# A change to a kernel

A Trainium2 kernel in Tile. Each change is traced through the code before it is run; then its result is given, and at the end why.

## The inputs

From the reference program:

~~~python
D_MODEL = 1024
BATCH = 1
SEQ = 1024
DEPTH = 2
DEC_BATCH = 8
DEC_SEQ = 16
PAST_LEN = 256
CHUNK = 64
N_A_LAYERS = max(1, DEPTH // 2)
N_B_LAYERS = DEPTH - N_A_LAYERS
HEAD_DIM = 64
FOX_HEADS = D_MODEL // HEAD_DIM
SWA_Q_HEADS = D_MODEL // HEAD_DIM
SWA_KV_HEADS = SWA_Q_HEADS // 4
SWA_GROUP = SWA_Q_HEADS // SWA_KV_HEADS
WINDOW = 128
WIN_CHUNKS = WINDOW // CHUNK
Q_BLOCK = 128
D_FF = -(-(8 * D_MODEL) // (3 * 256)) * 256
PLE_DIM = 256
EPS = 1e-6
SCALE = HEAD_DIM ** -0.5
kernel_name = 'yoco_fox_swa_sink_streaming_step'
_drawn_inputs = setup_inputs
def setup_inputs(seed: int = 0) -> dict:
    key = jax.random.key(seed)
    it = iter(jax.random.split(key, 40))
    f32 = jnp.float32
    D = D_MODEL
    def nrm(shape, scale=1.0):
        return jax.random.normal(next(it), shape, f32) * scale
    def gain(shape):
        return 1.0 + 0.02 * nrm(shape)
    swa_buf = min(WINDOW, PAST_LEN)
    return {
        'x_prompt': nrm((BATCH, SEQ, D)),
        'x_sample': nrm((DEC_BATCH, DEC_SEQ, D)),
        'cache_fox_k': nrm((N_A_LAYERS, DEC_BATCH, PAST_LEN, FOX_HEADS, HEAD_DIM)),
        'cache_fox_v': nrm((N_A_LAYERS, DEC_BATCH, PAST_LEN, FOX_HEADS, HEAD_DIM)),
        'cache_fox_logf': jax.nn.log_sigmoid(4.0 + nrm((N_A_LAYERS, DEC_BATCH, PAST_LEN, FOX_HEADS))),
        'cache_swa_k': nrm((DEC_BATCH, swa_buf, SWA_KV_HEADS, HEAD_DIM)),
        'cache_swa_v': nrm((DEC_BATCH, swa_buf, SWA_KV_HEADS, HEAD_DIM)),
        'p_prompt': nrm((DEPTH, BATCH, SEQ, PLE_DIM)),
        'p_sample': nrm((DEPTH, DEC_BATCH, DEC_SEQ, PLE_DIM)),
        'norm_mix_pre': gain((DEPTH, D)),
        'norm_mix_post': gain((DEPTH, D)),
        'norm_ffn_pre': gain((DEPTH, D)),
        'norm_ffn_post': gain((DEPTH, D)),
        'fox_w_in': nrm((N_A_LAYERS, D, 3 * FOX_HEADS * HEAD_DIM + FOX_HEADS), D ** -0.5),
        'fox_b_f': jnp.linspace(1.0, 6.0, FOX_HEADS, dtype=f32)[None, :] + 0.01 * nrm((N_A_LAYERS, FOX_HEADS)),
        'fox_w_out': nrm((N_A_LAYERS, FOX_HEADS * HEAD_DIM, D), (FOX_HEADS * HEAD_DIM) ** -0.5),
        'swa_w_q': nrm((N_B_LAYERS, D, SWA_Q_HEADS * HEAD_DIM), D ** -0.5),
        'swa_sinks': nrm((N_B_LAYERS, SWA_Q_HEADS), 0.5),
        'swa_w_out': nrm((N_B_LAYERS, SWA_Q_HEADS * HEAD_DIM, D), (SWA_Q_HEADS * HEAD_DIM) ** -0.5),
        'kv_norm': gain((D,)),
        'swa_w_kv': nrm((D, 2 * SWA_KV_HEADS * HEAD_DIM), D ** -0.5),
        'ffn_w_gate': nrm((DEPTH, D, D_FF), D ** -0.5),
        'ffn_w_up': nrm((DEPTH, D, D_FF), D ** -0.5),
        'ffn_w_down': nrm((DEPTH, D_FF, D), D_FF ** -0.5),
        'ple_norm': gain((DEPTH, D)),
        'ple_w_gate': nrm((DEPTH, D, D), D ** -0.5),
        'ple_b_gate': nrm((DEPTH, D), 0.02),
        'ple_w_proj': nrm((DEPTH, PLE_DIM, D), PLE_DIM ** -0.5),
    }
def setup_inputs(seed=0):
    import zlib
    import numpy as np
    out = dict(_drawn_inputs(seed))
    spreads = {}
    factors = {'norm_ffn_pre': 2.679,
     'norm_ffn_post': 3.822,
     'swa_sinks': 48.658,
     'kv_norm': 23.084,
     'ple_norm': 200.0,
     'ple_b_gate': 200.0}
    for name, (base, spread) in spreads.items():
        noise = np.random.default_rng([zlib.crc32(name.encode()), seed]).standard_normal(out[name].shape)
        drawn = base * np.exp(spread * noise) if base else spread * noise
        out[name] = __import__('jax').numpy.asarray(drawn.astype(out[name].dtype))
    for name, factor in factors.items():
        out[name] = (out[name] * factor).astype(out[name].dtype)
    return out
~~~

## The kernel

This version passes the check below. Parts that the changes do not touch are left out, as marked.

~~~python
from contextlib import ExitStack
import numpy as np
import concourse.bass as bass
import concourse.tile as tile
from concourse import mybir
from concourse._compat import with_exitstack
F32 = mybir.dt.float32
F32R = mybir.dt.float32r
I32 = mybir.dt.int32
AF = mybir.ActivationFunctionType
ALU = mybir.AluOpType
MULT, ADD, SUB, MIN = ALU.mult, ALU.add, ALU.subtract, ALU.min
P = 128
D = 1024
KT = 8
SEQ = 1024
T = 1152
C = 384
NC3 = 3
H = 16
HD = 64
NB = 8
FFT = 22
BIG = 1e30
EPS = 1e-6
# ... lines 26 to 31 stand in the diff
def tile_kernel(ctx: ExitStack, tc: tile.TileContext, i, o, upto=99):
    nc = tc.nc
    PSUM = bass.MemoryType.PSUM
    cp = ctx.enter_context(tc.tile_pool(name="cp", bufs=1))
    dr = ctx.enter_context(tc.tile_pool(name="dr", bufs=1, space=bass.MemoryType.DRAM))
    wp = ctx.enter_context(tc.tile_pool(name="wp", bufs=6))
    ap_ = ctx.enter_context(tc.tile_pool(name="ap", bufs=9))
    def const(name, shape):
# ... lines 40 to 50 stand in the diff
    pp_d = dr.tile([2, D, T], F32, name="pp_d")
    h_d = dr.tile([D, T], F32, name="h_d")
    q2_d = dr.tile([D, T], F32, name="q2_d")
# ... lines 54 to 61 stand in the diff
    def round_r(eng, out, in_):
        if eng == "a":
            nc.scalar.copy(out, in_)
        elif eng == "v":
            nc.vector.tensor_copy(out, in_)
        else:
            nc.gpsimd.tensor_scalar(out, in_, 1.0, 1.0, op0=MULT, op1=MULT)
    def low_part(out, x, hi):
        nc.vector.tensor_tensor(out, x, hi.bitcast(F32), SUB)
    class Weights:
        def __init__(self, specs, eng="a", ahead=2, gain=None):
            self.specs, self.eng, self.ahead, self.gain = specs, eng, ahead, gain
            self.done = []
        def load(self, k):
            src, gain = self.specs[k]
            n = src.shape[-1]
            raw = wp.tile([P, 1024], F32, name="wraw", tag="wraw", bufs=2)
            nc.sync.dma_start(raw[:, :n], src)
            if gain is not None:
                k0, nk = gain[1], gain[2]
                r3 = raw[:, :n].rearrange("p (k c) -> p k c", k=nk)
                g = gains[:, gain[0], k0:k0 + nk].unsqueeze(2).to_broadcast([P, nk, n // nk])
                nc.vector.tensor_tensor(r3, r3, g, MULT)
            hi = wp.tile([P, 1024], F32R, name="whi", tag="whi")
            lo = wp.tile([P, 1024], F32R, name="wlo", tag="wlo")
            round_r(self.eng, hi[:, :n], raw[:, :n])
            low_part(lo[:, :n], raw[:, :n], hi[:, :n])
            self.done.append((hi, lo))
        def get(self, k):
            while len(self.done) < min(len(self.specs), k + 1 + self.ahead):
                self.load(len(self.done))
            return self.done[k]
    def units(ap, gain=None):
        return [(ap[u], None if gain is None else (gain[0], *gain[1](u))) for u in range(ap.shape[0])]
    def mm3(ps, w, a, first, last):
        nc.tensor.matmul(ps, w[0], a[0], start=first, stop=False)
        nc.tensor.matmul(ps, w[0], a[1], start=False, stop=False)
        nc.tensor.matmul(ps, w[1], a[0], start=False, stop=last)
    def feat(ps, unit, a, nk=KT):
        hi = unit[0].rearrange("p (k c) -> p k c", c=P)
        lo = unit[1].rearrange("p (k c) -> p k c", c=P)
        for k in range(nk):
            mm3(ps, (hi[:, k, :], lo[:, k, :]), (a[0][:, k, :], a[1][:, k, :]),
                k == 0, k == nk - 1)
    def stats(src):
        acc = tp.tile([P, C], F32, name="acc", tag="acc", bufs=1)
        for k in range(KT):
            if k == 0:
                nc.scalar.activation(acc, src[:, k, :], AF.Square)
                continue
            sq = tp.tile([P, C], F32, name="sq", tag="sq", bufs=2)
# ... lines 113 to 118 stand in the diff
                             start=True, stop=True)
        v = tp.tile([R3, P], F32, name="rv", tag="rv", bufs=2)
        t = tp.tile([R3, P], F32, name="rt", tag="rt", bufs=2)
        y = tp.tile([R3, P], F32, name="ry", tag="ry", bufs=2)
        nc.vector.tensor_scalar(v, ps[:R3, :P], 1.0 / D, EPS, op0=MULT, op1=ADD)
        nc.vector.tensor_scalar(t.bitcast(I32), v.bitcast(I32), 1, None, op0=ALU.logical_shift_right)
        nc.vector.tensor_scalar(y.bitcast(I32), t.bitcast(I32), -1.0, RSQRT_MAGIC, op0=MULT, op1=ADD)
        for _ in range(3):
# ... lines 127 to 132 stand in the diff
                             start=j == 0, stop=j == 2)
        r = tp.tile([P, C], F32, name="rr", tag="rr", bufs=2)
        nc.scalar.copy(r, pr[:, :C])
        return r
    def normed(src, r, g):
        hi, lo = act_slot(F32R, "ahi"), act_slot(F32R, "alo")
        for k in range(KT):
            tmp = tp.tile([P, C], F32, name="tmp", tag="tmp", bufs=2)
            if g is None:
                nc.vector.tensor_tensor(tmp, src[:, k, :], r, MULT)
            else:
                nc.vector.scalar_tensor_tensor(tmp, src[:, k, :], gains[:, g, k:k + 1], r, MULT, MULT)
            round_r("a", hi[:, k, :], tmp)
            low_part(lo[:, k, :], tmp, hi[:, k, :])
        return hi, lo
# ... lines 148 to 158 left out
    def fm(dram, c):
        return dram[:, c * C:(c + 1) * C].rearrange("(k p) t -> p k t", p=P)
    def residual(y, r, g, hsrc, c):
        hv = fm(hsrc, c)
        for k in range(KT):
            st = tp.tile([P, C], F32, name="st", tag="st", bufs=2)
# ... lines 165 to 179 stand in the diff
        xt = act_slot(F32, "x")
        for k in range(0, KT, 2):
            dmaq[(k // 2) % 2].dma_start(xt[:, k:k + 2, :], fm(xT, c)[:, k:k + 2, :])
        return xt
    def ple_project(l, pw, c):
        praw, w2 = pw
        cs = slice(c * C, (c + 1) * C)
        phl = tp.tile([P, 2, 2, C], F32R, name="phl", tag="phl")
        round_r("a", phl[:, 0], praw[:, :, cs])
        low_part(phl[:, 1], praw[:, :, cs], phl[:, 0])
        for f in range(KT):
            fs = slice(f * P, (f + 1) * P)
            ps = psmm.tile([P, 512], F32, name="ps", tag="mm")
            for k, w in enumerate(w2):
                mm3(ps[:, :C], (w[0][:, fs], w[1][:, fs]), (phl[:, 0, k], phl[:, 1, k]),
                    k == 0, k == 1)
# ... lines 196 to 213 stand in the diff
    Wv = Weights(units(i["w_va"]) + units(i["w_vb"]) + units(i["w_vc"]))
# ... lines 215 to 220 stand in the diff
            for k in range(KT):
                if us[k // 2] is None:
                    us[k // 2] = Wv.get(4 * piece + k // 2)
                hi, lo = us[k // 2]
                ws = slice((k % 2) * n, (k % 2 + 1) * n)
                nc.tensor.matmul(ps[:, :n], ahi[:, k, ts], hi[:, ws], start=k == 0, stop=False)
                nc.tensor.matmul(ps[:, :n], ahi[:, k, ts], lo[:, ws], start=False, stop=False)
                nc.tensor.matmul(ps[:, :n], alo[:, k, ts], hi[:, ws], start=False, stop=k == KT - 1)
            ev = tp.tile([P, C], F32, name="ev", tag="ev", bufs=4)
# ... lines 230 to 234 left out
        if piece == 0:
# ... lines 236 to 245 left out
            nc.vector.tensor_tensor(s_, s_, e_, MULT)
            nc.vector.tensor_tensor(t_, s_, s_, MULT)
            nc.vector.tensor_scalar(e_, t_, 2.0 / 17, None, op0=MULT)
            for n_ in (15, 13, 11, 9, 7, 5, 3):
                nc.vector.scalar_tensor_tensor(e_, e_, 2.0 / n_, t_, ADD, MULT)
# ... lines 251 to 256 stand in the diff
            for half in range(2):
                ps = psmm.tile([P, 512], F32, name="ps", tag="mm")
                lo_t, hi_t = half * 512, half * 512 + 512
                blks = [j for j in range(NB) if j * P < hi_t]
                for j in blks:
                    t0 = max(lo_t, j * P)
# ... lines 263 to 273 left out
            nc.vector.tensor_tensor(nlf, lf[:, 8, :].unsqueeze(1).to_broadcast([P, 8, H]),
                                    bd.unsqueeze(2).to_broadcast([P, 8, H]), MULT)
            ps = psmm.tile([P, 512], F32, name="ps", tag="mm")
            nc.tensor.matmul(ps[:, :272], clf[:, 0, :], tri[:, :272], start=True, stop=False)
            nc.tensor.matmul(ps[:, 128:272], clf[:, 1, :], tri[:, :144], start=False, stop=False)
            nc.tensor.matmul(ps[:, 256:272], nlf.rearrange("p b h -> p (b h)"), tri16, start=False, stop=True)
# ... lines 280 to 301 stand in the diff
    pT = ph.enter_context(tc.tile_pool(name="pT", bufs=2, space=PSUM))
    pV = ph.enter_context(tc.tile_pool(name="pV", bufs=1, space=PSUM))
    cmask = tp.tile([P, P], F32, name="cmask", tag="cmask")
    nc.sync.dma_start(cmask, i["cmask"])
    oc = [act_slot(F32, "oc") for _ in range(NC3)]
    def split_dup(src_rows, name):
        raw = wp.tile([P, SEQ], F32, name=name, tag="wraw", bufs=2)
# ... lines 309 to 338 left out
            vn = tp.tile([16, 512], F32, name="vn", tag="vn", bufs=1)
            nc.sync.dma_start(vn, v_o[SEQ + b * 16:SEQ + (b + 1) * 16, g * 512:(g + 1) * 512])
            kc = tp.tile([P, 4, 256], F32, name="kc", tag="kc", bufs=1)
            nc.sync.dma_start(kc, i["ckT"][b, g * 512:(g + 1) * 512, :].rearrange("(k p) t -> p k t", p=P))
            vc = tp.tile([P, 2, 512], F32, name="vc", tag="vc", bufs=1)
# ... lines 344 to 382 left out
    def prep(hp):
        aux = ap_.tile([P, 3, SEQ], F32, name="aux", tag="act")
        vp = aux[:, 2, :].rearrange("p (j c) -> p j c", c=P)
        nc.sync.dma_start(vp, v_o[:SEQ, hp * P:(hp + 1) * P].rearrange("(j p) c -> p j c", p=P))
        st, FB, FD = [], [], []
        for e in range(2):
            h = 2 * hp + e
            rows = slice(h * HD, (h + 1) * HD)
            s = ap_.tile([P, 3, SEQ], F32R, name="qk", tag="act")
            raw = split_dup(q_d[rows, :SEQ], "qraw")
            round_r("p", s[:, 0, :], raw)
            nc.vector.tensor_tensor(s[HD:, 0, :], raw[HD:, :], s[HD:, 0, :].bitcast(F32), SUB)
            raw = split_dup(kT_o[rows, :SEQ], "kraw")
            round_r("p", s[:, 1, :], raw)
            low_part(s[:, 2, :], raw, s[:, 1, :])
            st.append(s)
            fb = tp.tile([P, SEQ], F32, name="FB", tag="FB", bufs=4)
            nc.sync.dma_start(fb, f_d[h:h + 1, :].to_broadcast([P, SEQ]))
            fd = aux[:, e, :].rearrange("p (j k) -> p j k", k=P)
            nc.gpsimd.tensor_tensor(fd, fb.rearrange("p (j k) -> p j k", k=P),
                                    cmask.unsqueeze(1).to_broadcast([P, NB, P]), ADD)
# ... lines 404 to 410 stand in the diff
            nxt = prep(hp + 1)
        for m in range(4):
            PT = []
            for e in range(2):
                s = st[e]
                pt_sb = [wp.tile([P, 4, 256], F32, name="PT", tag="wlo") for _ in range(1 + m // 2)]
                PT.append(pt_sb)
                for qi in range(2):
                    qb = 2 * m + qi
                    nk = (qb + 1) * P
                    tt = wp.tile([P, SEQ], F32, name="tt", tag="whi")
                    mn = None
                    for k0 in range(0, nk, 512):
                        w = min(512, nk - k0)
                        ps = pS.tile([P, 512], F32, name="S", tag="S")
                        wm = max(w, 256)
                        for part in (1, 2):
                            nc.tensor.matmul(ps[:, :wm], s[:, 0, qb * P:(qb + 1) * P], s[:, part, k0:k0 + wm],
                                             start=part == 1, stop=part == 2)
                        last = k0 + w == nk
# ... lines 431 to 437 left out
                            mo = tp.tile([P, 1], F32, name="mn", tag="mn", bufs=8)
# ... lines 439 to 448 left out
                        pt = pT.tile([P, 512], F32, name="pT", tag="T")
# ... lines 450 to 457 left out
            pv = pV.tile([P, 512], F32, name="pV", tag="V")
# ... lines 459 to 476 left out
    def layer_tail(l, oc):
        nonlocal tp, psmm, psst
        ph = ExitStack()
        tp = ph.enter_context(tc.tile_pool(name=f"tpt{l}", bufs=1))
        psmm = ph.enter_context(tc.tile_pool(name=f"mmt{l}", bufs=6, space=PSUM))
        psst = ph.enter_context(tc.tile_pool(name=f"stt{l}", bufs=2, space=PSUM))
        hprev = xT if l == 0 else h_d
        def split_o(c):
            hi, lo = act_slot(F32R, "ohi"), act_slot(F32R, "olo")
            for k in range(KT):
                round_r("a", hi[:, k, :], oc[c][:, k, :])
# ... lines 488 to 499 stand in the diff
        def out_body(f, c, w, last):
            if mix[c] is None:
                mix[c] = act_slot(F32, "mix")
# ... lines 503 to 515 stand in the diff
                specs += [(i["w_gate"][l, f], None), (i["w_up"][l, f], None)]
            specs += [(i["w_down"][l, f], None) for f in (2 * g, 2 * g + 1)]
        W = Weights(specs, ahead=1)
        NG = FFT // 2
        y = [None] * NC3
        b = [None] * NC3
        for g in range(NG):
            u0 = 6 * g
# ... lines 524 to 534 stand in the diff
                hi = tp.tile([P, C], F32R, name="hhi", tag="hhi", bufs=6)
                lo = tp.tile([P, C], F32R, name="hlo", tag="hlo", bufs=6)
                with tc.high_priority(offset=HP):
                    nc.vector.tensor_tensor(hf, sil, pu[:, :C], MULT)
# ... lines 539 to 544 stand in the diff
                wd = [W.get(u0 + 4), W.get(u0 + 5)]
                for f in range(KT):
                    fs = slice(f * P, (f + 1) * P)
                    ps = psmm.tile([P, 512], F32, name="pd", tag="mm")
                    for fi in range(2):
                        mm3(ps[:, :C], (wd[fi][0][:, fs], wd[fi][1][:, fs]), hid[fi, c], fi == 0, fi == 1)
                    if g == 0:
                        nc.scalar.copy(y[c][:, f, :], ps[:, :C])
# ... lines 553 to 567 stand in the diff
                for fi, c in order:
                    gu(fi, c)
                for c in range(NC3):
                    down(c)
        def ple_body(f, c, w, last):
            fs, cs = slice(f * P, (f + 1) * P), slice(c * C, (c + 1) * C)
# ... lines 574 to 579 stand in the diff
            nc.vector.tensor_tensor(gt, gt, pp, MULT)
# ... lines 581 to 611 stand in the diff
            for e in range(2):
                kd = tp.tile([P, C], F32, name="kd", tag="hlo", bufs=6)
                er = slice(e * HD, (e + 1) * HD)
                nc.scalar.copy(kd[:HD, :], ps[er, :C])
                nc.vector.tensor_copy(kd[HD:, :], ps[er, :C])
                kv = 2 * u + e
                round_r("a", Ks[c][:, kv, 0, :], kd)
                low_part(Ks[c][:, kv, 1, :], kd, Ks[c][:, kv, 0, :])
        for blk in range(3):
            ts = slice(blk * P, (blk + 1) * P)
            ps = psmm.tile([P, 512], F32, name="ps", tag="mm")
            for k in range(KT):
                hi, lo = W.get(2 + k // 4)
                ws = slice((k % 4) * 256, (k % 4 + 1) * 256)
# ... lines 626 to 647 stand in the diff
    nc.vector.tensor_scalar(nsk, sk, -1.0, None, op0=MULT)
    skr = tp.tile([P, 2], F32, name="skr", tag="skr")
    nc.sync.dma_start(skr, i["sink_rows"])
    nskr = tp.tile([P, 2], F32, name="nskr", tag="nskr")
    nc.vector.tensor_scalar(nskr, skr, -1.0, None, op0=MULT)
    hm = tp.tile([P, P], F32, name="hm", tag="hm")
    nc.sync.dma_start(hm, i["hm"])
    sel = tp.tile([P, 64], F32, name="sel", tag="sel")
# ... lines 656 to 745 stand in the diff
        nc.vector.memset(z, 0.0)
# ... lines 747 to 753 stand in the diff
        nc.sync.dma_start(zf[:HD, :, 0:16], q2v[:HD, :, bt])
        nc.sync.dma_start(zf[HD:, :, 16:32], q2v[HD:, :, bt])
        kc = tp.tile([P, 2, 144], F32, name="kc", tag="kc", bufs=2)
        nc.sync.dma_start(kc[:, :, :128], i["sckT"][b].rearrange("(u p) t -> p u t", p=P))
        nc.sync.dma_start(kc[:, :, 128:], k2v[:, :, bt])
        vc = tp.tile([P, 256], F32, name="vc", tag="vc", bufs=2)
        nc.sync.dma_start(vc, i["scvf"][b])
        vn = tp.tile([16, 256], F32, name="vn", tag="vn", bufs=2)
        nc.sync.dma_start(vn, sv_o[SEQ + b * 16:SEQ + (b + 1) * 16, :])
# ... lines 763 to 773 stand in the diff
            pts = tp.tile([P, 256], F32, name="pts", tag="pts", bufs=2)
            nc.vector.tensor_copy(pts[:, :P], pt[:, :P])
            nc.scalar.copy(pts[:16, P:256], pt[:16, P:256])
            pv = pV.tile([P, 512], F32, name="sV", tag="V")
# ... lines 778 to 783 stand in the diff
            nc.sync.dma_start(fm(yT, c), oc[c])
        return
    ph, _ = layer_tail(1, oc)
    ph.close()
# ... lines 788 to 856 left out
    yT, kT, v, lf, skT, sv = (np.asarray(g[n]) for n in ("yT", "kT", "v", "logf", "skT", "sv"))
    y = yT.T
    k = kT.T
    sk = skT.T
# ... lines 861 to 884 left out
~~~

## The check

Each version is built for the chip and then run in the instruction-level simulator with its race detector on. The run must end, and the outputs must be finite and agree with the reference within bounds. A version can fail by a data race, a semaphore race, a deadlock, NaN or inf, wrong values, a read of memory that it has not written, or a refusal by the build. The simulator fills memory that was never written with NaN and refuses most reads of bytes that still belong to an earlier tile. Tile gives a tile its slot at its first write; tiles of one tag take their slots in the order in which the code first writes them, while other ready work may be reordered; a deadlock over slots is found when the kernel is built.

## Change 1, to the kernel above

~~~diff
--- before.py
+++ after.py
@@ -26,6 +26,8 @@
 RSQRT_MAGIC = float(0x5F3759DF)
 ROUND_MAGIC = 12582912.0
 HP = 1000
+SERPENT = [0, 1, 2, 3, 4, 5, 6, 7, 1, 0, 6, 7]
+SERPENT_AT = [[0, 1, 2, 3, 4, 5, 6, 7], [9, 8, 2, 3, 4, 5, 6, 7], [9, 8, 2, 3, 4, 5, 10, 11]]
 (G_MIX0, G_MIX1, G_POST0, G_POST1, G_FFN0, G_FFN1, G_FPOST0, G_FPOST1,
  G_PLE0, G_PLE1, G_KV, B_PLE0, B_PLE1) = range(13)
 @with_exitstack
@@ -40,11 +42,8 @@
         t = cp.tile(shape, F32, name=name, tag=name)
         nc.sync.dma_start(t, i[name])
         return t
-    gains = const("gains", [P, 13, KT])
-    ident = const("ident", [P, P])
     ones = cp.tile([P, P], F32, name="ones", tag="ones")
     nc.vector.memset(ones, 1.0)
-    row32 = const("row32", [P, 3, P])
     q_d = dr.tile([D, T], F32, name="q_d")
     f_d = dr.tile([H, SEQ], F32, name="f_d")
     fs_d = dr.tile([P, 272], F32, name="fs_d")
@@ -54,8 +53,6 @@
     xT, yT = i["xT"], o["yT"]
     kT_o, v_o, logf_o = o["kT"], o["v"], o["logf"]
     skT_o, sv_o = o["skT"], o["sv"]
-    nc.sync.dma_start(o["sck"], i["swa_ck"])
-    nc.sync.dma_start(o["scv"], i["swa_cv"])
     dmaq = [nc.sync, nc.scalar]
     def act_slot(dt, name):
         return ap_.tile([P, KT, C], dt, name=name, tag="act")
@@ -113,6 +110,7 @@
             nc.scalar.activation(sq, src[:, k, :], AF.Square)
             nc.vector.tensor_tensor(acc, acc, sq, ADD)
         R3 = 3 * 32
+        yield
         ps = psst.tile([P, 512], F32, name="pstat", tag="st")
         for j in range(3):
             nc.tensor.matmul(ps[32 * j:32 * j + 32, :P], ones[:, :32], acc[:, j * P:(j + 1) * P],
@@ -127,6 +125,7 @@
             nc.vector.tensor_tensor(t, y, y, MULT)
             nc.vector.scalar_tensor_tensor(t, t, -0.5, v, MULT, MULT)
             nc.vector.scalar_tensor_tensor(y, t, 1.5, y, ADD, MULT)
+        yield
         pr = psst.tile([P, 512], F32, name="prms", tag="st")
         for j in range(3):
             nc.tensor.matmul(pr[:, j * P:(j + 1) * P], row32[:R3, j, :], y,
@@ -165,15 +164,30 @@
             nc.sync.dma_start(st, hv[:, k, :])
             nc.vector.scalar_tensor_tensor(y[:, k, :], y[:, k, :], gains[:, g, k:k + 1], r, MULT, MULT)
             nc.vector.tensor_tensor(y[:, k, :], y[:, k, :], st, ADD)
+    class Chains:
+        def __init__(self):
+            self.live = []
+        def add(self, gen):
+            next(gen)
+            self.live.append(gen)
+        def tick(self):
+            for gen in list(self.live):
+                if next(gen, gen) is gen:
+                    self.live.remove(gen)
+        def until(self, ready):
+            while not ready():
+                self.tick()
+    chains = Chains()
     ph = ExitStack()
     tp = ph.enter_context(tc.tile_pool(name="tp1", bufs=1))
     psmm = ph.enter_context(tc.tile_pool(name="mm1", bufs=6, space=PSUM))
     psst = ph.enter_context(tc.tile_pool(name="st1", bufs=2, space=PSUM))
+    def p_load(l, praw, c):
+        cs = slice(c * C, (c + 1) * C)
+        nc.sync.dma_start(praw[:, :, cs], i["pT"][l][:, cs].rearrange("(k p) t -> p k t", p=P))
     def ple_load(l):
         praw = ap_.tile([P, 2, T], F32, name="praw", tag="act")
-        for c in range(NC3):
-            cs = slice(c * C, (c + 1) * C)
-            nc.sync.dma_start(praw[:, :, cs], i["pT"][l][:, cs].rearrange("(k p) t -> p k t", p=P))
+        p_load(l, praw, 0)
         W = Weights(units(i["w_pp"][l]), ahead=0)
         return praw, (W.get(0), W.get(1))
     def x_load(c):
@@ -196,18 +210,34 @@
             ev = tp.tile([P, C], F32, name="ev", tag="ev", bufs=4)
             nc.scalar.copy(ev, ps[:, :C])
             nc.sync.dma_start(pp_d[l][fs, cs], ev)
+            if f % 3 == 2:
+                with tc.high_priority(offset=HP):
+                    chains.tick()
     a = [None] * NC3
     pw = ple_load(0)
-    x0 = [x_load(c) for c in range(NC3)]
+    x0 = [x_load(0)]
+    gains = const("gains", [P, 13, KT])
+    row32 = const("row32", [P, 3, P])
+    p_load(0, pw[0], 1)
+    p_load(0, pw[0], 2)
+    x0 += [x_load(1), x_load(2)]
+    ident = const("ident", [P, P])
+    def first_norm(c):
+        r = yield from stats(x0[c])
+        a[c] = normed(x0[c], r, G_MIX0)
+    with tc.high_priority(offset=HP):
+        chains.add(first_norm(0))
     ple_project(0, pw, 0)
-    a[0] = normed(x0[0], stats(x0[0]), G_MIX0)
     ple_project(0, pw, 1)
+    chains.add(first_norm(1))
     ple_project(0, pw, 2)
-    a[1] = normed(x0[1], stats(x0[1]), G_MIX0)
     pw = ple_load(1)
-    for c in range(NC3):
+    p_load(1, pw[0], 1)
+    p_load(1, pw[0], 2)
+    ple_project(1, pw, 0)
+    chains.add(first_norm(2))
+    for c in range(1, NC3):
         ple_project(1, pw, c)
-    a[2] = normed(x0[2], stats(x0[2]), G_MIX0)
     bf = tp.tile([P, H], F32, name="bf", tag="bf")
     nc.sync.dma_start(bf, i["b_f"].to_broadcast([P, H]))
     lf = tp.tile([P, 9, H], F32, name="lf", tag="lf")
@@ -215,6 +245,7 @@
     for piece, (n, col) in enumerate(((272, 0), (384, 256), (384, 640))):
         us = [Wv.get(4 * piece + u) if u < 3 else None for u in range(4)]
         for blk in range(9):
+            chains.until(lambda: a[blk // 3] is not None)
             ahi, alo = a[blk // 3]
             ts = slice((blk % 3) * P, (blk % 3 + 1) * P)
             ps = psmm.tile([P, 512], F32, name="ps", tag="mm")
@@ -251,6 +282,7 @@
             nc.vector.scalar_tensor_tensor(e_, e_, 2.0, s_, ADD, MULT)
             nc.vector.tensor_tensor(lf, m_, e_, SUB)
             nc.sync.dma_start(logf_o.rearrange("(b p) h -> p b h", p=P), lf)
+        if piece == 1:
             tri = tp.tile([P, 1024], F32, name="tri", tag="tri")
             nc.sync.dma_start(tri, i["tri"])
             fsb = tp.tile([H, SEQ], F32, name="fsb", tag="fsb")
@@ -280,22 +312,7 @@
             fs = tp.tile([P, 272], F32, name="fs", tag="fs")
             nc.scalar.copy(fs, ps[:, :272])
             nc.sync.dma_start(fs_d, fs)
-    Wqk = Weights(units(i["w_qk"]))
-    for u in range(16):
-        for c in range(NC3):
-            ps = psmm.tile([P, 512], F32, name="ps", tag="mm")
-            feat(ps[:, :C], Wqk.get(u), a[c])
-            ev = tp.tile([P, C], F32, name="ev", tag="ev", bufs=4)
-            rows = slice((u // 2) * P, (u // 2 + 1) * P)
-            if u % 2 == 0:
-                nc.scalar.copy(ev, ps[:, :C])
-                nc.sync.dma_start(kT_o[rows, c * C:(c + 1) * C], ev)
-            else:
-                nc.scalar.activation(ev, ps[:, :C], AF.Copy, scale=-(HD ** -0.5))
-                nc.sync.dma_start(q_d[rows, c * C:(c + 1) * C], ev)
     ph.close()
-    if upto < 1:
-        return
     ph = ExitStack()
     tp = ph.enter_context(tc.tile_pool(name="tp2", bufs=1))
     pS = ph.enter_context(tc.tile_pool(name="pS", bufs=5, space=PSUM))
@@ -404,7 +421,24 @@
             FB.append(fb)
             FD.append(fd)
         return vp, st, FB, FD
-    nxt = prep(0)
+    Wqk = Weights(units(i["w_qk"]))
+    for u in range(16):
+        if u == 15:
+            nxt = prep(0)
+        for c in range(NC3):
+            ps = pS.tile([P, 512], F32, name="ps", tag="S")
+            feat(ps[:, :C], Wqk.get(u), a[c])
+            ev = tp.tile([P, C], F32, name="ev", tag="kc" if (3 * u + c) % 2 else "vc", bufs=1)
+            rows = slice((u // 2) * P, (u // 2 + 1) * P)
+            if u % 2 == 0:
+                nc.scalar.copy(ev, ps[:, :C])
+                nc.sync.dma_start(kT_o[rows, c * C:(c + 1) * C], ev)
+            else:
+                nc.scalar.activation(ev, ps[:, :C], AF.Copy, scale=-(HD ** -0.5))
+                nc.sync.dma_start(q_d[rows, c * C:(c + 1) * C], ev)
+    if upto < 1:
+        ph.close()
+        return
     for hp in range(8):
         vp, st, FB, FD = nxt
         if hp < 7:
@@ -488,12 +522,10 @@
                 low_part(lo[:, k, :], oc[c][:, k, :], hi[:, k, :])
             return hi, lo
         def serpentine(ws, body):
-            order = list(range(KT)) + [1, 0] + [6, 7]
-            W = Weights([(ws[f], None) for f in order], ahead=1)
-            at = [list(range(KT)), [9, 8] + list(range(2, KT)), [9, 8, 2, 3, 4, 5, 10, 11]]
+            W = Weights([(ws[f], None) for f in SERPENT], ahead=1)
             for c in range(NC3):
                 for f in (range(KT) if c != 1 else reversed(range(KT))):
-                    body(f, c, W.get(at[c][f]), (f == KT - 1) if c != 1 else (f == 0))
+                    body(f, c, W.get(SERPENT_AT[c][f]), (f == KT - 1) if c != 1 else (f == 0))
         oa = [split_o(c) for c in range(NC3)]
         mix = [None] * NC3
         a = [None] * NC3
@@ -503,13 +535,24 @@
             ps = psmm.tile([P, 512], F32, name="ps", tag="mm")
             feat(ps[:, :C], w, oa[c])
             nc.scalar.copy(mix[c][:, f, :], ps[:, :C])
+            chains.tick()
             if last:
-                r = stats(mix[c])
-                residual(mix[c], r, G_POST0 + l, hprev, c)
-                nc.sync.dma_start(fm(h_d, c), mix[c])
-                r = stats(mix[c])
-                a[c] = normed(mix[c], r, G_FFN0 + l)
+                chains.add(after_mix(c))
+        def after_mix(c):
+            r = yield from stats(mix[c])
+            residual(mix[c], r, G_POST0 + l, hprev, c)
+            nc.sync.dma_start(fm(h_d, c), mix[c])
+            r = yield from stats(mix[c])
+            a[c] = normed(mix[c], r, G_FFN0 + l)
+        def after_ffn(c):
+            r = yield from stats(y[c])
+            residual(y[c], r, G_FPOST0 + l, h_d, c)
+            r = yield from stats(y[c])
+            b[c] = normed(y[c], r, G_PLE0 + l)
         serpentine(i["w_out"][l], out_body)
+        if l == 0:
+            nc.sync.dma_start(o["sck"], i["swa_ck"])
+            nc.sync.dma_start(o["scv"], i["swa_cv"])
         specs = []
         for g in range(FFT // 2):
             for f in (2 * g, 2 * g + 1):
@@ -524,11 +567,13 @@
             hid = {}
             def gu(fi, c):
                 wg, wu = W.get(u0 + 2 * fi), W.get(u0 + 2 * fi + 1)
+                chains.until(lambda: a[c] is not None)
                 pg = psmm.tile([P, 512], F32, name="pg", tag="mm")
                 feat(pg[:, :C], wg, a[c])
                 sil = tp.tile([P, C], F32, name="sil", tag="sil", bufs=2)
                 with tc.high_priority(offset=HP):
                     nc.scalar.activation(sil, pg[:, :C], AF.Silu)
+                chains.tick()
                 pu = psmm.tile([P, 512], F32, name="pu", tag="mm")
                 feat(pu[:, :C], wu, a[c])
                 hf = tp.tile([P, C], F32, name="hf", tag="hf", bufs=2)
@@ -539,6 +584,7 @@
                     round_r("a", hi, hf)
                     low_part(lo, hf, hi)
                 hid[fi, c] = (hi, lo)
+                chains.tick()
             def down(c):
                 if g == 0:
                     y[c] = act_slot(F32, "y")
@@ -553,15 +599,14 @@
                     else:
                         with tc.high_priority(offset=HP):
                             nc.vector.tensor_tensor(y[c][:, f, :], y[c][:, f, :], ps[:, :C], ADD)
+                    if f % 4 == 3:
+                        chains.tick()
             if g == NG - 1:
                 for c in range(NC3):
                     gu(0, c)
                     gu(1, c)
                     down(c)
-                    r = stats(y[c])
-                    residual(y[c], r, G_FPOST0 + l, h_d, c)
-                    r = stats(y[c])
-                    b[c] = normed(y[c], r, G_PLE0 + l)
+                    chains.add(after_ffn(c))
             else:
                 order = [(fi, c) for c in range(NC3) for fi in range(2)] if g == 0 else \
                         [(fi, c) for fi in range(2) for c in range(NC3)]
@@ -574,6 +619,7 @@
             pp = tp.tile([P, C], F32, name="pp", tag="hhi", bufs=6)
             nc.sync.dma_start(pp, pp_d[l][fs, cs])
             ps = psmm.tile([P, 512], F32, name="ps", tag="mm")
+            chains.until(lambda: b[c] is not None)
             feat(ps[:, :C], w, b[c])
             gt = tp.tile([P, C], F32, name="gt", tag="hlo", bufs=6)
             nc.scalar.activation(gt, ps[:, :C], AF.Sigmoid, bias=gains[:, B_PLE0 + l, f:f + 1])
@@ -581,31 +627,29 @@
             nc.vector.tensor_tensor(y[c][:, f, :], y[c][:, f, :], gt, ADD)
             if l == 1:
                 nc.sync.dma_start(yT[fs, cs], y[c][:, f, :])
-            elif last:
+            chains.tick()
+            if l == 0 and last:
                 nc.sync.dma_start(fm(h_d, c), y[c])
-                if upto >= 4:
-                    r = stats(y[c])
-                    a2.append(normed(y[c], r, None))
-        a2 = []
+                chains.add(after_ple(c))
+        def after_ple(c):
+            r = yield from stats(y[c])
+            a2[c] = normed(y[c], r, None)
+        a2 = [None] * NC3
         serpentine(i["w_pg"][l], ple_body)
         return ph, a2
     ph, a = layer_tail(0, oc)
-    if upto < 4:
-        ph.close()
-        for c in range(NC3):
-            t = act_slot(F32, "dbg")
-            nc.sync.dma_start(t, fm(h_d, c))
-            nc.sync.dma_start(fm(yT, c), t)
-        return
+    w_q = units(i["w_q2"], (G_MIX1, lambda u: (0, 8)))
     spec = units(i["w_k2"], (G_KV, lambda u: (0, 8))) + units(i["w_v2"], (G_KV, lambda u: (4 * u, 4))) \
-        + units(i["w_q2"], (G_MIX1, lambda u: (0, 8)))
+        + [w_q[u] for u in SERPENT]
     W = Weights(spec, ahead=2)
     Ks = [ap_.tile([P, 4, 2, C], F32R, name="Ks", tag="act") for _ in range(NC3)]
     for c in range(NC3):
         cs = slice(c * C, (c + 1) * C)
         for u in range(2):
+            chains.until(lambda: a[c] is not None)
             ps = psmm.tile([P, 512], F32, name="ps", tag="mm")
             feat(ps[:, :C], W.get(u), a[c])
+            chains.tick()
             ev = tp.tile([P, C], F32, name="ev", tag="hhi", bufs=6)
             nc.scalar.copy(ev, ps[:, :C])
             nc.sync.dma_start(skT_o[u * P:(u + 1) * P, cs], ev)
@@ -626,22 +670,16 @@
                 nc.tensor.matmul(ps[:, :256], a[c][0][:, k, ts], hi[:, ws], start=k == 0, stop=False)
                 nc.tensor.matmul(ps[:, :256], a[c][0][:, k, ts], lo[:, ws], start=False, stop=False)
                 nc.tensor.matmul(ps[:, :256], a[c][1][:, k, ts], hi[:, ws], start=False, stop=k == KT - 1)
+            chains.tick()
             ev = tp.tile([P, C], F32, name="ev", tag="hhi", bufs=6)
             nc.scalar.copy(ev[:, :256], ps[:, :256])
             nc.sync.dma_start(sv_o[c * C + blk * P:c * C + (blk + 1) * P, :], ev[:, :256])
-    for u in range(KT):
-        for c in range(NC3):
-            ps = psmm.tile([P, 512], F32, name="ps", tag="mm")
-            feat(ps[:, :C], W.get(4 + u), a[c])
-            ev = tp.tile([P, C], F32, name="ev", tag="hhi", bufs=6)
-            nc.scalar.activation(ev, ps[:, :C], AF.Copy, scale=-(HD ** -0.5))
-            nc.sync.dma_start(q2_d[u * P:(u + 1) * P, c * C:(c + 1) * C], ev)
     ph.close()
     ph = ExitStack()
     tp = ph.enter_context(tc.tile_pool(name="tp8", bufs=1))
-    pS = ph.enter_context(tc.tile_pool(name="pS8", bufs=4, space=PSUM))
+    pS = ph.enter_context(tc.tile_pool(name="pS8", bufs=5, space=PSUM))
     pT = ph.enter_context(tc.tile_pool(name="pT8", bufs=2, space=PSUM))
-    pV = ph.enter_context(tc.tile_pool(name="pV8", bufs=2, space=PSUM))
+    pV = ph.enter_context(tc.tile_pool(name="pV8", bufs=1, space=PSUM))
     sk = tp.tile([P, H], F32, name="sk", tag="sk")
     nc.sync.dma_start(sk, i["sinks"].to_broadcast([P, H]))
     nsk = tp.tile([P, H], F32, name="nsk", tag="nsk")
@@ -656,90 +694,25 @@
     nc.sync.dma_start(sel, i["sel"])
     sab = tp.tile([P, 2, 144], F32, name="sab", tag="sab")
     nc.sync.dma_start(sab, i["sab"].rearrange("u p k -> p u k"))
-    Vs = ap_.tile([P, NB, 256], F32, name="Vs", tag="act")
-    nc.sync.dma_start(Vs, sv_o[:SEQ, :].rearrange("(j p) c -> p j c", p=P))
-    oc = [act_slot(F32, "oc") for _ in range(NC3)]
-    def softmax_sink(tt, w, mn, sink_col):
-        l = tp.tile([P, 1], F32, name="l", tag="l", bufs=6)
-        es = tp.tile([P, 1], F32, name="es", tag="es", bufs=6)
-        nc.scalar.activation(tt, tt, AF.Exp, bias=mn, scale=-1.0, accum_out=l)
-        nc.scalar.activation(es, sink_col, AF.Exp, bias=mn, scale=1.0)
+    oc = [None] * NC3
+    Vs = [None] * NC3
+    def load_v(c):
+        if Vs[c] is None:
+            Vs[c] = tp.tile([P, 3, 256], F32, name="Vs", tag="Vs", bufs=3)
+            nc.sync.dma_start(Vs[c], sv_o[c * C:(c + 1) * C, :].rearrange("(j p) c -> p j c", p=P))
+    def queries(npass, c):
+        for u in (range(KT) if npass != 1 else reversed(range(KT))):
+            ps = pS.tile([P, 512], F32, name="ps", tag="S")
+            feat(ps[:, :C], W.get(4 + SERPENT_AT[npass][u]), a[c])
+            ev = tp.tile([P, C], F32, name="ev", tag="ev", bufs=2)
+            nc.scalar.activation(ev, ps[:, :C], AF.Copy, scale=-(HD ** -0.5))
+            nc.sync.dma_start(q2_d[u * P:(u + 1) * P, c * C:(c + 1) * C], ev)
+    def sink_norm(l, mn, sink, w):
+        es = tp.tile([P, w], F32, name="es", tag="es", bufs=4)
+        nc.vector.tensor_tensor(es, sink, mn, ADD)
+        nc.scalar.activation(es, es, AF.Exp)
         nc.vector.tensor_tensor(l, l, es, ADD)
         nc.vector.reciprocal(l, l)
-        return l
-    for c in range(NC3):
-        blocks = [n for n in range(3 * c, 3 * c + 3) if n < NB]
-        for u in range(2):
-            Qs = ap_.tile([P, 8, C], F32R, name="Qs", tag="act")
-            AB = []
-            for e in range(2):
-                ab = tp.tile([P, 4, 256], F32, name="ab", tag="ab", bufs=2)
-                nc.sync.dma_start(ab, i["ab"][2 * u + e].rearrange("g p k -> p g k"))
-                AB.append(ab)
-                for g0 in range(0, 4, 2):
-                    raw = wp.tile([P, 2, C], F32, name="q2raw", tag="wraw", bufs=2)
-                    qv = q2_d[u * 512 + g0 * P:u * 512 + (g0 + 2) * P, c * C:(c + 1) * C].rearrange(
-                        "(g p) t -> p g t", p=P)[e * HD:(e + 1) * HD]
-                    nc.sync.dma_start(raw[:HD], qv)
-                    nc.sync.dma_start(raw[HD:], qv)
-                    qs = Qs[:, e * 4 + g0:e * 4 + g0 + 2, :]
-                    round_r("p", qs, raw)
-                    nc.vector.tensor_tensor(qs[HD:], raw[HD:], qs[HD:].bitcast(F32), SUB)
-            for n in blocks:
-                nw = P if n == 0 else 256
-                PT = []
-                qo = (n % 3) * P
-                for e in range(2):
-                    kv = 2 * u + e
-                    pt_sb = tp.tile([P, 2, 512], F32, name="PT", tag="PT", bufs=3)
-                    PT.append(pt_sb)
-                    for g in range(4):
-                        hd = 4 * kv + g
-                        lq = Qs[:, e * 4 + g, qo:qo + P]
-                        ps = pS.tile([P, 512], F32, name="S", tag="S")
-                        tt = tp.tile([P, 256], F32, name="tt", tag="tt", bufs=4)
-                        if n % 3 == 0:
-                            segs = [(0, Ks[c], 0, 0)] if n == 0 else \
-                                [(0, Ks[c - 1], P, P), (256, Ks[c], 0, 0)]
-                        else:
-                            segs = [(0, Ks[c], qo - P, 0)]
-                        for (p0, kt, k0, _) in segs:
-                            for part in range(2):
-                                nc.tensor.matmul(ps[:, p0:p0 + 256], lq, kt[:, kv, part, k0:k0 + 256],
-                                                 start=part == 0 and p0 == 0,
-                                                 stop=part == 1 and p0 == segs[-1][0])
-                        if n == 0:
-                            cols = [(0, P, 0, P)]
-                        elif n % 3 == 0:
-                            cols = [(P, P, 0, 0), (256, P, P, P)]
-                        else:
-                            cols = [(0, 256, 0, 0)]
-                        mn = nsk[:, hd:hd + 1]
-                        for (p0, w, t0, a0) in cols:
-                            mo = tp.tile([P, 1], F32, name="mn", tag="mn", bufs=8)
-                            nc.vector.tensor_tensor_reduce(
-                                out=tt[:, t0:t0 + w], in0=ps[:, p0:p0 + w], in1=AB[e][:, g, a0:a0 + w],
-                                scale=1.0, scalar=mn, op0=ADD, op1=MIN, accum_out=mo)
-                            mn = mo
-                        l = softmax_sink(tt[:, :nw], nw, mn, sk[:, hd:hd + 1])
-                        nc.gpsimd.tensor_scalar(tt[:, :nw], tt[:, :nw], l, 1.0, op0=MULT, op1=MULT)
-                        pt = pT.tile([P, 512], F32, name="pT", tag="T")
-                        for j in range(nw // P):
-                            nc.tensor.transpose(pt[:, j * P:(j + 1) * P], tt[:, j * P:(j + 1) * P], ident)
-                        dst = pt_sb[:, :nw // P, g * P:(g + 1) * P]
-                        src = pt[:, :nw].rearrange("p (j q) -> p j q", q=P)
-                        if g % 2:
-                            nc.vector.tensor_copy(dst, src)
-                        else:
-                            nc.scalar.copy(dst, src)
-                pv = pV.tile([P, 512], F32, name="pV", tag="V")
-                nj = nw // P
-                for j in range(nj):
-                    for e in range(2):
-                        kv = 2 * u + e
-                        nc.tensor.matmul(pv[e * HD:(e + 1) * HD, :], Vs[:, n - nj + 1 + j, kv * HD:(kv + 1) * HD],
-                                         PT[e][:, j, :], start=j == 0, stop=j == nj - 1)
-                nc.scalar.copy(oc[c][:, u * 4:u * 4 + 4, qo:qo + P], pv.rearrange("p (g q) -> p g q", q=P))
     qz = []
     for n_ in range(2):
         z = tp.tile([P, 2, 4, 32], F32, name=f"qz{n_}", tag=f"qz{n_}")
@@ -747,7 +720,7 @@
         qz.append(z)
     q2v = q2_d[:, SEQ:T].rearrange("(k p) t -> p k t", p=P)
     k2v = skT_o[:, SEQ:T].rearrange("(u p) t -> p u t", p=P)
-    for b in range(8):
+    def swa_sample(b):
         z = qz[b % 2]
         bt = slice(b * 16, (b + 1) * 16)
         zf = z.rearrange("p u g t -> p (u g) t")
@@ -763,11 +736,13 @@
         for u in range(2):
             ps = pS.tile([P, 512], F32, name="sS", tag="S")
             nc.tensor.matmul(ps[:, :144], z[:, u].rearrange("p g t -> p (g t)"), kc[:, u, :], start=True, stop=True)
-            mn = tp.tile([P, 1], F32, name="mn", tag="mn", bufs=8)
-            tt = tp.tile([P, 256], F32, name="tt", tag="tt", bufs=4)
+            mn = tp.tile([P, 1], F32, name="mns", tag="mns", bufs=4)
+            tt = tp.tile([P, 144], F32, name="tts", tag="tts", bufs=3)
             nc.vector.tensor_tensor_reduce(out=tt[:, :144], in0=ps[:, :144], in1=sab[:, u, :], scale=1.0,
                                            scalar=nskr[:, u:u + 1], op0=ADD, op1=MIN, accum_out=mn)
-            l = softmax_sink(tt[:, :144], 144, mn, skr[:, u:u + 1])
+            l = tp.tile([P, 1], F32, name="ls", tag="ls", bufs=4)
+            nc.scalar.activation(tt[:, :144], tt[:, :144], AF.Exp, bias=mn, scale=-1.0, accum_out=l)
+            sink_norm(l, mn, skr[:, u:u + 1], 1)
             pt = pT.tile([P, 512], F32, name="sT", tag="T")
             nc.tensor.transpose(pt[:, :P], tt[:, :P], ident)
             nc.tensor.transpose(pt[:16, P:256], tt[:, P:144], ident)
@@ -778,6 +753,95 @@
             nc.tensor.matmul(pv[:, :P], pts[:, :P], vc[:, u * P:(u + 1) * P], start=True, stop=False)
             nc.tensor.matmul(pv[:, :P], pts[:16, P:256], vn[:, u * P:(u + 1) * P], start=False, stop=True)
             heads_out(pv[:, :P], l, oc[2][:, u * 4:u * 4 + 4, 256 + b * 16:256 + (b + 1) * 16])
+    def swa(c, u):
+        load_v(max(c - 1, 0))
+        load_v(c)
+        if oc[c] is None:
+            oc[c] = act_slot(F32, "oc")
+        blocks = [n for n in range(3 * c, 3 * c + 3) if n < NB]
+        Qs = ap_.tile([P, 8, C], F32R, name="Qs", tag="act")
+        AB = []
+        for e in range(2):
+            ab = tp.tile([P, 4, 256], F32, name="ab", tag="ab", bufs=2)
+            nc.sync.dma_start(ab, i["ab"][2 * u + e].rearrange("g p k -> p g k"))
+            AB.append(ab)
+            for g0 in range(0, 4, 2):
+                raw = wp.tile([P, 2, C], F32, name="q2raw", tag="wraw", bufs=2)
+                qv = q2_d[u * 512 + g0 * P:u * 512 + (g0 + 2) * P, c * C:(c + 1) * C].rearrange(
+                    "(g p) t -> p g t", p=P)[e * HD:(e + 1) * HD]
+                nc.sync.dma_start(raw[:HD], qv)
+                nc.sync.dma_start(raw[HD:], qv)
+                qs = Qs[:, e * 4 + g0:e * 4 + g0 + 2, :]
+                round_r("p", qs, raw)
+                nc.vector.tensor_tensor(qs[HD:], raw[HD:], qs[HD:].bitcast(F32), SUB)
+        for n in blocks:
+            nw = P if n == 0 else 256
+            PT = []
+            qo = (n % 3) * P
+            for e in range(2):
+                kv = 2 * u + e
+                pt_sb = wp.tile([P, 2, 512], F32, name="PT", tag="wlo")
+                PT.append(pt_sb)
+                tt = wp.tile([P, 4, 256], F32, name="tt", tag="whi")
+                mn = tp.tile([P, 4], F32, name="mn", tag="mn", bufs=6)
+                l = tp.tile([P, 4], F32, name="l", tag="l", bufs=6)
+                if n % 3:
+                    segs, cols = [(0, Ks[c], qo - P)], [(0, 256, 0)]
+                elif n == 0:
+                    segs, cols = [(0, Ks[c], 0)], [(0, P, P)]
+                else:
+                    segs, cols = [(0, Ks[c - 1], P), (256, Ks[c], 0)], [(P, P, 0), (256, P, P)]
+                for g in range(4):
+                    lq = Qs[:, e * 4 + g, qo:qo + P]
+                    ps = pS.tile([P, 512], F32, name="S", tag="S")
+                    for (p0, kt, k0) in segs:
+                        for part in range(2):
+                            nc.tensor.matmul(ps[:, p0:p0 + 256], lq, kt[:, kv, part, k0:k0 + 256],
+                                             start=part == 0 and p0 == 0,
+                                             stop=part == 1 and p0 == segs[-1][0])
+                    m_in = nsk[:, 4 * kv + g:4 * kv + g + 1]
+                    t0 = 0
+                    for (p0, w, a0) in cols:
+                        last = p0 == cols[-1][0]
+                        m_out = mn[:, g:g + 1] if last else tp.tile([P, 1], F32, name="mp", tag="mp", bufs=4)
+                        nc.vector.tensor_tensor_reduce(
+                            out=tt[:, g, t0:t0 + w], in0=ps[:, p0:p0 + w], in1=AB[e][:, g, a0:a0 + w],
+                            scale=1.0, scalar=m_in, op0=ADD, op1=MIN, accum_out=m_out)
+                        m_in = m_out
+                        t0 += w
+                    nc.scalar.activation(tt[:, g, :nw], tt[:, g, :nw], AF.Exp, bias=mn[:, g:g + 1], scale=-1.0,
+                                         accum_out=l[:, g:g + 1])
+                sink_norm(l, mn, sk[:, 4 * kv:4 * kv + 4], 4)
+                for g in range(4):
+                    nc.gpsimd.tensor_scalar(tt[:, g, :nw], tt[:, g, :nw], l[:, g:g + 1], 1.0, op0=MULT, op1=MULT)
+                for j in range(nw // P):
+                    pt = pT.tile([P, 512], F32, name="pT", tag="T")
+                    for g in range(4):
+                        nc.tensor.transpose(pt[:, g * P:(g + 1) * P], tt[:, g, j * P:(j + 1) * P], ident)
+                    if j:
+                        nc.vector.tensor_copy(pt_sb[:, j, :], pt)
+                    else:
+                        nc.scalar.copy(pt_sb[:, j, :], pt)
+            pv = pV.tile([P, 512], F32, name="pV", tag="V")
+            nj = nw // P
+            for j in range(nj):
+                kb = n - nj + 1 + j
+                for e in range(2):
+                    kv = 2 * u + e
+                    nc.tensor.matmul(pv[e * HD:(e + 1) * HD, :], Vs[kb // 3][:, kb % 3, kv * HD:(kv + 1) * HD],
+                                     PT[e][:, j, :], start=j == 0, stop=j == nj - 1)
+            nc.scalar.copy(oc[c][:, u * 4:u * 4 + 4, qo:qo + P], pv.rearrange("p (g q) -> p g q", q=P))
+            done[0] += 1
+            if done[0] % 2 == 0:
+                swa_sample(done[0] // 2 - 1)
+    done = [0]
+    order = (2, 0, 1)
+    queries(0, order[0])
+    for npass, c in enumerate(order):
+        if npass < 2:
+            queries(npass + 1, order[npass + 1])
+        for u in ((0, 1) if npass != 1 else (1, 0)):
+            swa(c, u)
     ph.close()
     if upto < 6:
         for c in range(NC3):
~~~

### Trace

**Step 1. The hunks in order.**
- `SERPENT` and `SERPENT_AT` become module constants. The loads of `gains`, `ident` and `row32` move later, and the `sck`/`scv` copies move into the layer tail.
- `stats` becomes a generator with two yields. `Chains` advances such generators, and ticks are placed in `ple_project`, `out_body`, `gu`, `down`, `ple_body` and the K/V loop.
- Input loads are reordered. `tri` and its dependents move under `piece == 1`.
- The `Wqk` loop moves into the attention phase (tag `S`; `ev` under tags `kc`/`vc`), with `prep(0)` at u = 15.
- Layer tail: `after_mix`, `after_ffn` and `after_ple` replace straight code.
- Last attention: `w_q2` units are loaded in `SERPENT` order; q2 is computed by `queries` in passes interleaved with `swa`; `tt` moves to `wp` tag `whi`, `PT` to `wp` tag `wlo`; PSUM is 5 + 2 + 1 banks; `Vs` is split into three.

**Step 2. Late constants.** Is `gains` or `row32` used before its load? `ple_load(0)` builds `Weights(units(i["w_pp"][l]), ahead=0)` with no gain. The first use of `row32` is after the second yield of `stats`, and of `gains` in `normed`. Both come after `gains = const(...)` and `row32 = const(...)`; `chains.add(first_norm(0))` stands below them.

**Step 3. First norms.** `add` runs to the first yield. `ple_project` ticks at f = 2 and f = 5, so the second tick finishes the generator and sets `a[0]` in project 0. Any remainder is forced by `chains.until(lambda: a[blk // 3] is not None)`. Slots of tag `act` (9): praw 1, x 3, a[0] 2, a[1] 2, second praw 1, which is 9. By then x0[0] and the first praw have had their last readers written, so a[2] obtains space.

**Step 4. Moved `Wqk`.** `prep(0)` at u = 15 reads rows 0..127 of `kT_o` and `q_d`, which u = 0 and u = 1 wrote. Its three `act` tiles join the six of `a`, making 9; `oc` is written later, once `a` has ended. `Wqk.get(13)` already loaded unit 15, so no weight load queues behind `prep(0)`'s `wraw` tiles. Nothing blocks here.

**Step 5. Layer tail chains.** Does a consumer take a missing operand? `gu` has `until(... a[c] ...)`, and `ple_body` has `until(... b[c] ...)`. Slots: oa 6 + mix 3 is 9; a[0] follows the last reader of oa[0], and so on. With y 3 and a 6, b[0] follows the last `gu` of c = 0. For a2, b[0] is released by the end of pass 0. All these waits point back to instructions written earlier.

**Step 6. K/V loop.** `after_ple(2)` is added at the end. At c = 0 the ticks for u = 0 and u = 1 finish it. Live `act` tiles are then a2 6 and Ks[0], plus y[2] until its norm ends; Ks[1] and Ks[2] fit as the y tiles go. `until` guards `a[c]`.

**Step 7. Which q2 weights stay alive.** `spec` has 2 + 2 + 12 = 16 entries, with q2 at indices 4..15. `queries` uses `W.get(4 + SERPENT_AT[npass][u])`.
- Pass 0 (c = 2): 4, 5, 6, 7, 8, 9, 10, 11.
- Pass 1 (c = 0, u reversed): 11, 10, 9, 8, 7, 6, 12, 13.
- Pass 2 (c = 1): 13, 12, 6, 7, 8, 9, 14, 15.

Indices 6, 7, 8, 9 are therefore read in all three passes, and 12 and 13 in passes 1 and 2. The `whi` and `wlo` tags have the pool's `bufs=6`. After pass 0, 4 and 5 are finished; 6..11 fill the six slots. Units 12 and 13 enter when pass 1 is done with 11 and 10. Is pass 1 itself stuck? Its first two units are 11 and 10, already resident, so it proceeds. At its end the six slots of each tag hold 6, 7, 8, 9, 12, 13, and every one still has a pass-2 reader.

**Step 8. What runs between pass 1 and pass 2.** The driver, with `order = (2, 0, 1)`:
- `queries(0, 2)`;
- npass 0: `queries(1, 0)`, then `swa(2, 0)`, `swa(2, 1)`;
- npass 1: `queries(2, 1)`, then `swa(0, ...)`.

So both calls of `swa` for c = 2 are written before pass 2. Their first block (n = 6) makes `tt = wp.tile([P, 4, 256], ..., tag="whi")` and `pt_sb = wp.tile([P, 2, 512], ..., tag="wlo")`. Neither has a free slot. In addition, `W.get(12)` and `W.get(13)` in pass 1 asked, through `ahead=2`, for loads of 14 and 15, so two more `whi` tiles stand ahead of `tt` in the tag's order.

**Step 9. Can pass 2 overtake and free a slot?** Ready work may be reordered, so the question is whether pass 2's matmuls can start. They write `ps = pS.tile(..., tag="S")`. The S tiles of `swa(2, *)` come first in that tag, and `pS8` has 5 slots. Block 6 alone makes 4 S tiles for e = 0 and 4 for e = 1; both calls make 2 × 2 × 8 = 32, plus those of `swa_sample`. An S tile's slot returns only after its reader, `tensor_tensor_reduce(out=tt[:, g, ...], in0=ps[...])`, which is the first write of `tt` and needs the `whi` slot.

**Step 10. The cycle.** `tt` of block 6 waits for a `whi` slot. The slots are held by 6, 7, 8, 9, 12, 13 until pass 2 reads them. Pass 2's first `ps` waits behind all S tiles of `swa(2, *)`. After five of those are written, the S slots are full and their reader is `tt`'s write. No participant can move. Would another slot count rescue it? `wp` is opened with `bufs=6`, and `load` creates `whi` and `wlo` without their own `bufs`, so six is the number. The same weights also occupy all of `wlo`, so `PT` would be stuck too.

**Step 11. Remaining places, briefly.** SBUF bytes in this phase: `act` 9 × 12288 = 110592, `wp` 2 × 24576 + 8192 = 57344; the printed `tp8` tiles add about 35 KiB, below the roughly 208 KiB usable that the Trainium skill's SBUF page gives, with constants near 3 KiB. PSUM is exactly 8 banks. The sample count is 4 + 6 + 6 = 16 blocks, giving b = 0..7. `oc[2]` is set by the first `swa` call. `gpsimd.tensor_scalar` on `tt` touches SBUF only, which that engine needs, having no PSUM access. `sink_norm` forms exp(sink + mn), the same value as before.

**Step 12. Weighing.** Earlier phases show no missing producer and no slot shortage. The cycle of steps 7 to 10 does not depend on timing: six weights with later readers fill a six-slot tag, while the code between needs that tag and gates those readers through tag `S`. The forecast is a deadlock over slots, found when the kernel is built, before any value is computed.

Verdict before the run: it deadlocks (chance of passing: 4 in 100).

### Result

The version deadlocked.

~~~text
DeadlockException: Deadlock detected!
Tile ab_18191 (needed by I-18192, InstDMACopy from kernel.py::766) is waiting for a slot of tag 'ab' (without tag= or offset=, a tile's tag is its name) of pool 'tp8' (bufs=2); all of that tag's slots are held by ab_17881, ab_17893.
Tile kc_18932 (needed by I-18933, InstDMACopy from kernel.py::730) is waiting for a slot of tag 'kc' (without tag= or offset=, a tile's tag is its name) of pool 'tp8' (bufs=2); all of that tag's slots are held by kc_18131, kc_18441.
Tile vc_18935 (needed by I-18936, InstDMACopy from kernel.py::733) is waiting for a slot of tag 'vc' (without tag= or offset=, a tile's tag is its name) of pool 'tp8' (bufs=2); all of that tag's slots are held by vc_18134, vc_18444.
Tile vn_18937 (needed by I-18938, InstDMACopy from kernel.py::735) is waiting for a slot of tag 'vn' (without tag= or offset=, a tile's tag is its name) of pool 'tp8' (bufs=2); all of that tag's slots are held by vn_18136, vn_18446.
Tile whi_17809 (needed by I-17811, InstTensorCopy from kernel.py::61) is waiting for a slot of tag 'whi' (without tag= or offset=, a tile's tag is its name) of pool 'wp' (bufs=6); all of that tag's slots are held by whi_17361, whi_17396, whi_17431, whi_17466, whi_17571, whi_17606.
Tile q2raw_17883 (needed by I-17884, InstDMACopy from kernel.py::772) is waiting for a slot of tag 'wraw' of pool 'wp' (bufs=2); all of that tag's slots are held by wraw_17806, wraw_17841.
If the tiles on a line above must be live at the same time, raise bufs= for their tag or give some of them another tag.
  line 945, in kernel: with tile.TileContext(nc) as tc:
~~~

## Trying a fix

Steps 7 to 10 found this: `whi_17809` (unit 14) waits on six `whi` slots, units 6 to 9, 12 and 13. Raws `wraw_17806` and `wraw_17841` also stop `q2raw_17883`. The cure must leave no resident weight needed past `swa(2, ...)`; separate `tt` and `PT` tags would leave `wraw` stuck.

~~~diff
--- before.py
+++ after.py
@@ -641,5 +641,5 @@
     w_q = units(i["w_q2"], (G_MIX1, lambda u: (0, 8)))
     spec = units(i["w_k2"], (G_KV, lambda u: (0, 8))) + units(i["w_v2"], (G_KV, lambda u: (4 * u, 4))) \
-        + [w_q[u] for u in SERPENT]
+        + [w_q[u] for u in SERPENT[:10]] + w_q
     W = Weights(spec, ahead=2)
     Ks = [ap_.tile([P, 4, 2, C], F32R, name="Ks", tag="act") for _ in range(NC3)]
@@ -704,5 +704,6 @@
         for u in (range(KT) if npass != 1 else reversed(range(KT))):
             ps = pS.tile([P, 512], F32, name="ps", tag="S")
-            feat(ps[:, :C], W.get(4 + SERPENT_AT[npass][u]), a[c])
+            at = SERPENT_AT[npass][u] if npass < 2 else 10 + u
+            feat(ps[:, :C], W.get(4 + at), a[c])
             ev = tp.tile([P, C], F32, name="ev", tag="ev", bufs=2)
             nc.scalar.activation(ev, ps[:, :C], AF.Copy, scale=-(HD ** -0.5))
~~~

Pass 2 reads fresh indices 14 to 21, so pass 1 ends every earlier weight. Only prefetched 14 and 15 stay across `swa(2, ...)`, leaving four slots each in `whi` and `wlo`, where a block needs two; their raws drain and free `wraw`. Six more units are loaded and no bytes are added. The main risk is a value or slot fault in the new attention code, which the deadlock kept from running. Chance of passing: 84 in 100.

The patched version passed the check.

The run confirms that fresh loads for pass 2 let the build finish and the outputs agree; the patched version was not run on a chip. The patch cures the fault and gives up the reuse of six resident units between passes 1 and 2. "The cure must leave no resident weight needed past `swa(2, ...)`" is too strong: units 14 and 15 still cross it. No run tested either hunk alone.

## Why change 1 failed

Weights kept for a later pass hold their slots through whatever is written in between. Where the later readers are gated behind that code, as here through tag `S`, it must fit in the slots left, and a prefetched unit without one also keeps its `wraw` tile. The orders come from the check: a slot is given at the first write, in code order within a tag.

Before the change nothing crossed. The q2 loop used each unit for all three chunks and ended before the attention was written, and `tt` and `PT` had tags of their own in `tp8`.

On a chip. The build stops while the instructions are being ordered, so no program exists and nothing reaches a chip.

The trace in hindsight. The forecast was right. Steps 7 and 8 decided it: six weights kept for pass 2 fill `whi`, with `swa(2, *)` written in between, and 14 and 15 standing ahead.

Step 10 is false in "After five of those are written, the S slots are full": the `q2raw` tile has no `wraw` slot, so `Qs` is not filled and no S matmul of `swa(2, *)` can run. Pass 2 likely waits on order under tag `S`, not on fullness. The message prints no `S` line.

The same step's "`tt` of block 6 waits for a `whi` slot" names a wait that the message does not print: the `whi` tile it prints is unit 14's, and `q2raw` blocks before `tt` is reached. The `wraw` slots were missed. The `wlo` claim is plausible; the message does not print it.

To carry over. When code using a shared tag is put between two uses of prefetched weights, count the tiles that must outlive it, and the tiles that it needs at once, against that tag's slots. Count the staging tiles that the prefetch parks against the slots of their own tag.
